# A change to a kernel

A Trainium2 kernel in Tile. Each change is traced through the code before it is run; then its result is given, and at the end why.

## The inputs

From the reference program:

~~~python
D_MODEL = 2048
BATCH = 1
SEQ = 1024
DEPTH = 1
D_MIX = D_MODEL
D_GMLP = D_MIX // 2
D_LRU = D_MIX - D_GMLP
CHUNK = 128
GMLP_HEAD_DIM = 128
N_GMLP_HEADS = D_GMLP // GMLP_HEAD_DIM
LRU_BLOCK = 128
N_LRU_BLOCKS = D_LRU // LRU_BLOCK
CONV_WIDTH = 4
LRU_C = 8.0
D_PLE = 256
EPS = 1e-6
D_IN_PROJ = 3 * D_GMLP + 2 * D_LRU
kernel_name = "hymba_gmlp_rglru_sandwich_ple"
_first_inputs = setup_inputs
_narrow_inputs = setup_inputs
~~~

The reference program's inputs, by name, type and shape:

~~~text
x: float32 [1, 1024, 2048]
p: float32 [1, 1, 1024, 256]
pre_g: float32 [1, 2048]
w_in: float32 [1, 2048, 5120]
gmlp_ln_g: float32 [1, 1024]
gmlp_ln_b: float32 [1, 1024]
gmlp_ws: float32 [1, 8, 128, 128]
gmlp_bs: float32 [1, 8, 128]
conv_w: float32 [1, 4, 1, 1024]
conv_b: float32 [1, 1024]
w_a: float32 [1, 8, 128, 128]
b_a: float32 [1, 8, 128]
w_x: float32 [1, 8, 128, 128]
b_x: float32 [1, 8, 128]
lam: float32 [1, 1024]
gmlp_out_g: float32 [1, 1024]
lru_out_g: float32 [1, 1024]
w_out: float32 [1, 2048, 2048]
post_g: float32 [1, 2048]
w_pe: float32 [1, 256, 2048]
w_pg: float32 [1, 2048, 2048]
~~~

## The kernel

This version passes the check below. Parts that the changes do not touch are left out, as marked.

~~~python
from contextlib import ExitStack
import concourse.bass as bass
import concourse.tile as tile
from concourse import mybir
from concourse.masks import make_identity
from concourse._compat import with_exitstack
F32 = mybir.dt.float32
F32R = mybir.dt.float32r
AF = mybir.ActivationFunctionType
ALU = mybir.AluOpType
P = 128
T = 1024
D = 2048
TH = 512
NH = 8
NC = 4
EPS = 1e-6
N_RAW = 5
N_HL = 3
N_ACT = 32
N_LD = 4
N_H = 10
_COLS = [("pre_g", 16), ("ln_g", 8), ("ln_b", 8), ("conv_w", 32), ("conv_b", 8), ("b_a", 8),
         ("b_x", 8), ("lam", 8), ("gmlp_out_g", 8), ("lru_out_g", 8), ("post_g", 16)]
_OFF = {}
_n = 0
for _name, _w in _COLS:
# ... lines 28 to 41 stand in the diff
    pool = ctx.enter_context(tc.tile_pool(name="work", bufs=1))
    zp = ctx.enter_context(tc.tile_pool(name="zp", bufs=8, space=bass.MemoryType.PSUM))
    dpool = ctx.enter_context(tc.tile_pool(name="spill", bufs=1, space=bass.MemoryType.DRAM))
    HALF = [slice(0, TH), slice(TH, T)]
    load, store = nc.sync, nc.scalar
    def dram(name, *shape):
        return dpool.tile(list(shape), F32, name=name)
    def quarters(name):
        return [[dram(f"{name}{q}_{c}", P, 2, TH) for c in range(NC)] for q in range(4)]
    xn_d, y_d, yn_d, o_d, h_d = (quarters(n) for n in ("xn", "y", "yn", "o", "h"))
    m_d = [[dram(f"m{h}_{j}", P, TH) for j in range(2)] for h in range(NH)]
    pe_d = [dram(f"pe{u}", P, 4, TH) for u in range(NH)]
    def parts(name, n, names):
        return [{k: dram(f"{name}{u}_{k}", P, TH) for k in names} for u in range(n)]
    cv = cpool.tile([P, NCOL], F32, name="cv")
    ones_r = cpool.tile([P, P], F32R, name="ones_r")
    ones = ones_r.bitcast(F32)
    ident = cpool.tile([P, P], F32, name="ident")
    def col(name, i):
        o = _OFF[name] + i
        return cv[:, o:o + 1]
    def t_raw():
        return pool.tile([P, T], F32, tag="raw", bufs=N_RAW, name="w_raw")
    def t_act(name, dtype=F32, shape=(P, 2, TH)):
        return pool.tile(list(shape), dtype, tag="act", bufs=N_ACT, name=name)
    def t_ld(name, shape=(P, 2, TH), dtype=F32):
        return pool.tile(list(shape), dtype, tag="ld", bufs=N_LD, name=name)
    def t_h(name):
        return pool.tile([P, TH], F32, tag="h", bufs=N_H, name=name)
    def t_halo(name):
        return pool.tile([P, TH + 3], F32, tag="h", bufs=N_H, name=name)
    def psum(name="z"):
        return zp.tile([P, TH], F32, tag="z", name=name)
    def sub(out, a, b, engine=None):
        (engine or nc.vector).tensor_tensor(out=out, in0=a, in1=b, op=ALU.subtract)
    def add(out, a, b, engine=None):
        (engine or nc.vector).tensor_tensor(out=out, in0=a, in1=b, op=ALU.add)
    def mul(out, a, b, engine=None):
        (engine or nc.vector).tensor_tensor(out=out, in0=a, in1=b, op=ALU.mult)
    def copy(out, src):
        nc.scalar.activation(out=out, in_=src, func=AF.Copy)
    def split(hi, lo, src):
        copy(hi, src)
        sub(lo, src, hi.bitcast(F32))
    def rsqrt_small(dst, src, n):
        s = cpool.tile([P, n], F32, tag=f"rs_s{n}", bufs=2, name="rs_s")
        nc.scalar.activation(out=s, in_=src, func=AF.Sqrt)
        nc.vector.reciprocal(out=dst, in_=s)
        mul(s, dst, dst)
        mul(s, s, src)
        nc.vector.tensor_scalar(out=s, in0=s, scalar1=-0.5, scalar2=1.5, op0=ALU.mult, op1=ALU.add)
        mul(dst, dst, s)
    def rms_small(accs, n, dst):
        m = dst.shape[1]
        ps = psum("g")
        for j in range(m):
            for i, acc in enumerate(accs):
                nc.tensor.matmul(ps[:, j:j + 1], lhsT=acc[:, j * P:(j + 1) * P], rhs=ones[:, 0:1],
                                 start=i == 0, stop=i == len(accs) - 1)
        v = cpool.tile([P, m], F32, tag=f"rms_v{m}", bufs=2, name="rms_v")
        nc.vector.tensor_scalar(out=v, in0=ps[:, 0:m], scalar1=1.0 / n, scalar2=EPS,
                                op0=ALU.mult, op1=ALU.add)
        rsqrt_small(dst, v, m)
    def spread(src, dst):
# ... lines 106 to 117 stand in the diff
        if first:
            nc.scalar.activation(out=acc, in_=src, func=AF.Square)
        else:
            tmp = t_h("sq") if tmp is None else tmp
            nc.scalar.activation(out=tmp, in_=src, func=AF.Square)
            add(acc, acc, tmp, nc.gpsimd)
    def norm_half(accs, n, name, j):
        small = cpool.tile([P, 4], F32, tag="small", bufs=4, name="small")
        rms_small(accs, n, small)
        dst = t_h(name)
        spread(small, dst)
        return dst
    class Acts:
        def __init__(self, fetch):
            self.fetch, self.made = fetch, {}
        def put(self, v, c, src):
            a = t_act("a" + v + "h", F32R), t_act("a" + v + "l", F32R)
            split(a[0], a[1], src)
            self.made[v, c] = a
        def quarter(self, v, c):
            if (v, c) not in self.made:
                self.put(v, c, self.fetch({"11": 0, "12": 1, "21": 2, "22": 3}[v], c))
        def t12(self, c):
            if ("T1", c) in self.made:
                return
            x11, x12 = self.fetch(0, c), self.fetch(1, c)
            sub(x12, x12, x11)
            x22 = self.fetch(3, c)
# ... lines 146 to 166 stand in the diff
        def __init__(self, w, n, acts, turned=False):
            self.w, self.n, self.acts, self.turned = w, n, acts, turned
        def raw(self, q, j):
            t = t_raw()
            load.dma_start(out=t, in_=self.w[j, q])
            return t
        def hl(self, raw):
            hl = pool.tile([P, 2, T], F32R, tag="hl", bufs=N_HL, name="w_hl")
            split(hl[:, 0], hl[:, 1], raw)
            return hl
        def run(self, pss, v, hl, j, fresh=True):
            m = 8 // self.n
            for i in range(m):
                kp = j * m + i
                a = [x[:, kp % 2] for x in self.acts.made[v, kp // 2]]
                for n, (w, x) in enumerate(((0, 0), (1, 0), (0, 1))):
                    for u, ps in enumerate(pss):
                        if self.turned:
                            l, r = a[x][:, u * P:(u + 1) * P], hl[:, w, i * TH:(i + 1) * TH]
                        else:
                            o = (i * self.n + u) * P
                            l, r = hl[:, w, o:o + P], a[x]
                        nc.tensor.matmul(ps, lhsT=l, rhs=r, start=fresh and kp == 0 and n == 0,
                                         stop=kp == 7 and n == 2, skip_group_check=True)
        def each(self, f, *lists):
            return [f(u, *(x[u] for x in lists)) for u in range(self.n)]
        def chunks(self, j):
            m = 8 // self.n
            return range(j * m // 2, (j * m + m + 1) // 2)
        def set1(self, p1, p2, u2, u4):
            tiles = range(self.n)
            pa = [psum() for _ in tiles]
            a11 = []
            for j in tiles:
                for c in self.chunks(j):
                    self.acts.quarter("11", c)
                a11.append(self.raw(0, j))
                self.run(pa, "11", self.hl(a11[-1]), j)
            self.each(p1, pa)
            pb = [psum() for _ in tiles]
            for j in tiles:
                for c in self.chunks(j):
# ... lines 209 to 239 stand in the diff
                    add(a12, a12, a11)
                    self.run(pa, "T3", self.hl(a11), j)
                    self.run(pb, "22", self.hl(a12), j)
# ... lines 243 to 257 stand in the diff
                self.run(pa, "T3", self.hl(a11), j)
# ... lines 259 to 272 stand in the diff
                self.run(pb, "22", self.hl(a12), j)
            self.each(p3, pb)
    def groups(w, sizes, acts):
        at = 0
        for n in sizes:
            yield at, Group(w[at:at + n], n, acts)
            at += n
    class First1:
        def __init__(self, d, at, done, turned=False):
            self.d, self.at, self.done, self.t = d, at, done, {}
        def p1(self, u, ps):
            self.t[u, 1] = t_h("c11")
            copy(self.t[u, 1], ps)
        def p2(self, u, ps):
            t = self.t[u, 1]
            add(t, t, ps)
            self.done(self.at + u, t)
        def u2(self, u, ps):
            self.t[u, 2] = t_h("u2")
            copy(self.t[u, 2], ps)
            store.dma_start(out=self.d[self.at + u]["u2"], in_=self.t[u, 2])
        def u4(self, u, ps, b):
            t = t_h("u4")
            if b is None:
                copy(t, ps)
            else:
                add(t, self.t[u, 2], b)
            store.dma_start(out=self.d[self.at + u]["u4"], in_=t)
        def run(self, group):
            group.set1(self.p1, self.p2, self.u2, self.u4)
    store.dma_start(out=cv, in_=cols)
    make_identity(nc, ident)
    nc.vector.tensor_scalar(out=ones_r, in0=ident, scalar1=0.0, scalar2=1.0, op0=ALU.mult, op1=ALU.add)
    cs = cpool.tile([P, 8], F32, name="cs")
    ncs = cpool.tile([P, 8], F32, name="ncs")
    def softplus8():
# ... lines 309 to 312 left out
        nc.vector.tensor_scalar(out=z, in0=y, scalar1=2.0, scalar2=None, op0=ALU.add)
# ... lines 314 to 317 left out
        for d in (17, 15, 13, 11, 9, 7, 5, 3, 1):
            mul(q, q, z2)
            nc.vector.tensor_scalar(out=q, in0=q, scalar1=1.0 / d, scalar2=None, op0=ALU.add)
        mul(q, q, z)
        nc.vector.tensor_scalar(out=z2, in0=lam, scalar1=-1.0, scalar2=0.0, op0=ALU.mult, op1=ALU.max)
        nc.vector.scalar_tensor_tensor(out=q, in0=q, scalar=2.0, in1=z2, op0=ALU.mult, op1=ALU.add)
        nc.vector.tensor_scalar(out=cs, in0=q, scalar1=8.0, scalar2=None, op0=ALU.mult)
        nc.vector.tensor_scalar(out=ncs, in0=q, scalar1=-8.0, scalar2=None, op0=ALU.mult)
    pa = []
    we_raw = [t_raw()]
    pr = []
    for k in range(2):
        pr.append(t_act("pr"))
        load.dma_start(out=pr[k], in_=pT[k].rearrange("p (j t) -> p j t", j=2))
        if k == 0:
            load.dma_start(out=we_raw[0], in_=w_e[0])
    for k in range(2):
        pa.append((t_act("pah", F32R), t_act("pal", F32R)))
        split(pa[k][0], pa[k][1], pr[k])
    xr = {}
    accx = [t_act("accx") for _ in range(2)]
    def load_x(q, c):
        xr[q, c] = t_act("xr")
        load.dma_start(out=xr[q, c], in_=xq[q, c])
    def square_x(q, c):
        j = q % 2
        if (q, c) in ((0, 0), (1, 0)):
            nc.scalar.activation(out=accx[j], in_=xr[q, c], func=AF.Square)
        else:
            tmp = t_ld("xsq")
            nc.scalar.activation(out=tmp, in_=xr[q, c], func=AF.Square)
            add(accx[j], accx[j], tmp, nc.gpsimd if j else nc.vector)
    order = [(q, c) for c in range(NC) for q in range(4)]
    rb = []
    def norm_x():
        for j in range(2):
            rb.append(norm_half([accx[j][:, 0], accx[j][:, 1]], D, "rb", j))
    def normed_x(q, c):
        for e in range(2):
            nc.vector.scalar_tensor_tensor(out=xr[q, c][:, e], in0=xr[q, c][:, e],
                                           scalar=col("pre_g", 8 * (q // 2) + 2 * c + e),
                                           in1=rb[q % 2], op0=ALU.mult, op1=ALU.mult)
        store.dma_start(out=xn_d[q][c], in_=xr[q, c])
    for n in range(4):
        if n:
            we_raw.append(t_raw())
            load.dma_start(out=we_raw[n], in_=w_e[n])
        for qc in order[6 * n:6 * n + 6]:
            load_x(*qc)
        hl = pool.tile([P, 2, T], F32R, tag="hl", bufs=N_HL, name="w_hl")
        split(hl[:, 0], hl[:, 1], we_raw[n])
        for qc in order[6 * n:6 * n + 6]:
            square_x(*qc)
        if n == 3:
            norm_x()
        for b in range(4 * n, 4 * n + 4):
            pss = [psum(), psum()]
            for k in range(2):
                o = ((b - 4 * n) * 2 + k) * P
                for i, (w, x) in enumerate(((0, 0), (1, 0), (0, 1))):
                    for j, ps in enumerate(pss):
                        nc.tensor.matmul(ps, lhsT=hl[:, w, o:o + P], rhs=pa[k][x][:, j],
                                         start=k == 0 and i == 0, stop=k == 1 and i == 2)
            for j, ps in enumerate(pss):
                t = t_h("pe")
                copy(t, ps)
                store.dma_start(out=pe_d[b % 8][:, 2 * (b // 8) + j], in_=t)
    softplus8()
    def fetch_x(q, c):
        t = t_ld("xn")
# ... lines 388 to 410 stand in the diff
    class LastV:
        def __init__(self):
            self.u = {}
        def tile_of(self, tb):
            if tb not in gv:
                gv[tb] = t_act("gv")
            return gv[tb]
        def gelu(self, tb, r):
            dst = self.tile_of(tb)[:, r]
            nc.scalar.activation(out=dst, in_=dst, func=AF.Gelu_apprx_tanh)
            nc.vector.bn_stats(out=st[:, tb, r], in_=dst)
        def fetch(self, u):
            for k in ("u2", "u4"):
                self.u[u, k] = t_h(k)
                load.dma_start(out=self.u[u, k], in_=v_d[u][k])
            load.dma_start(out=self.tile_of(u)[:, 0], in_=v_d[u]["c11"])
            self.gelu(u, 0)
        def p7(self, u, ps):
            self.fetch(u)
            add(self.tile_of(u + 4)[:, 1], self.u[u, "u4"], ps)
            self.gelu(u + 4, 1)
        def p74(self, u, ps):
            add(self.tile_of(u)[:, 1], self.u[u, "u2"], ps)
            self.gelu(u, 1)
        def p3(self, u, ps):
            add(self.tile_of(u + 4)[:, 0], self.u[u, "u4"], ps)
            self.gelu(u + 4, 0)
    lv = LastV()
    Group(w_v, 4, ax2, True).set2(lv.p7, lv.p74, lv.p3)
    ws = t_ld("ws", (P, NH, P))
    load.dma_start(out=ws, in_=wsT)
    for h in range(NH):
        nc.gpsimd.affine_select(out=ws[:, h], in_=ws[:, h], compare_op=ALU.is_ge, fill=0.0,
                                base=0, pattern=[[1, P]], channel_multiplier=-1)
    mb = t_ld("mb", (P, NH, P))
    load.dma_start(out=mb, in_=bs.broadcast_to([P, NH * P]).rearrange("p (h t) -> p h t", h=NH))
    for n in range(2):
        ps = psum("g")
        nc.tensor.matmul(ps, lhsT=ones, rhs=ws[:, 4 * n:4 * n + 4, :], start=True, stop=True)
        for h in range(4 * n, 4 * n + 4):
            o = (h - 4 * n) * P
            nc.vector.scalar_tensor_tensor(out=mb[:, h], in0=ps[:, o:o + P], scalar=col("ln_b", h),
                                           in1=mb[:, h], op0=ALU.mult, op1=ALU.add)
    mv = cpool.tile([P, 8, 2], F32, name="mv")
    var = cpool.tile([P, 8], F32, name="var")
    rv = cpool.tile([P, 8], F32, name="rv")
    for tb in range(8):
        nc.vector.bn_aggr(out=mv[:, tb], in_=st[:, tb].rearrange("p a b -> p (a b)"))
    nc.vector.tensor_scalar(out=var, in0=mv[:, :, 1], scalar1=EPS, scalar2=None, op0=ALU.add)
    rsqrt_small(rv, var, 8)
# ... lines 461 to 479 stand in the diff
        cw = [col("conv_w", 4 * b + j) for j in range(4)]
        nc.vector.tensor_scalar(out=xc, in0=xb[:, 3:], scalar1=cw[3], scalar2=col("conv_b", b),
                                op0=ALU.mult, op1=ALU.add)
        for j in (2, 1, 0):
# ... lines 484 to 489 stand in the diff
            wg = cpool.tile([P, 2 * P], F32, tag="wg", bufs=1, name="wg")
            load.dma_start(out=wg, in_=w_ax[b])
            self.wgs = cpool.tile([P, 2, 2 * P], F32R, tag="wgs", bufs=1, name="wgs")
            split(self.wgs[:, 0], self.wgs[:, 1], wg)
            for j, k in enumerate(("c11", "u4")):
                self.xb[j] = t_halo("xb")
                load.dma_start(out=self.xb[j][:, 3:], in_=l_d[b][k])
            self.u2 = t_h("gb")
            load.dma_start(out=self.u2, in_=l_d[b]["u2"])
            nc.vector.memset(self.xb[0][:, 0:3], 0.0)
# ... lines 500 to 509 stand in the diff
            b = self.b
            if j == 0:
                nc.vector.tensor_copy(out=self.xb[1][:, 0:3], in_=self.xb[0][:, TH:TH + 3])
            xc = conv(b, self.xb[j])
# ... lines 514 to 519 stand in the diff
                ps = psum("g")
                for m, (w, x) in enumerate(((wh, xch), (wh, xcl), (wl, xch))):
                    nc.tensor.matmul(ps, lhsT=w, rhs=x, start=m == 0, stop=m == 2)
                nc.scalar.activation(out=dst, in_=ps, func=AF.Sigmoid, bias=col(bias, b))
            th, q = t_h("th"), t_h("q")
            nc.scalar.activation(out=th, in_=r, func=AF.Tanh, scale=cs[:, b:b + 1])
            mul(i, i, xc)
            nc.scalar.activation(out=q, in_=g, func=AF.Sigmoid)
            mul(g, g, q)
            nc.scalar.activation(out=r, in_=r, func=AF.Exp, scale=ncs[:, b:b + 1])
            nc.scalar.activation(out=q, in_=r, func=AF.Square)
            nc.vector.scalar_tensor_tensor(out=th, in0=q, scalar=1.0, in1=th, op0=ALU.add, op1=ALU.mult)
            nc.scalar.activation(out=th, in_=th, func=AF.Sqrt)
            if j == 0:
                nc.vector.memset(th[:, 0:1], 1.0)
            mul(i, i, th)
            nc.vector.tensor_tensor_scan(out=q, data0=r, data1=i,
                                         initial=0.0 if j == 0 else self.carry,
                                         op0=ALU.mult, op1=ALU.add)
            if j == 0:
                self.carry = cpool.tile([P, 1], F32, tag="carry", bufs=2, name="carry")
                nc.vector.tensor_copy(out=self.carry, in_=q[:, TH - 1:TH])
# ... lines 542 to 550 stand in the diff
        def put(self, k):
            def f(u, ps):
# ... lines 553 to 570 stand in the diff
            load.dma_start(out=m, in_=m_d[h][j])
            nc.scalar.activation(out=u, in_=u, func=AF.Gelu_apprx_tanh)
            mul(m, m, u)
            nc.scalar.activation(out=u, in_=g, func=AF.Sigmoid)
            mul(g, g, u)
            mul(m, m, g)
            store.dma_start(out=y_d[2 + j][h // 2][:, h % 2], in_=m)
            add_sq(acc[:, HALF[j]], m, h == 0, u)
        def p1(self, u, ps):
            self.u0 = t_h("u0")
            copy(self.u0, ps)
# ... lines 582 to 601 stand in the diff
        t = t_ld("y")
        if (q, c) in normed:
            load.dma_start(out=t, in_=yn_d[q][c])
            return t
# ... lines 606 to 613 stand in the diff
                                           scalar=col("gmlp_out_g" if i else "lru_out_g", 2 * c + e),
                                           in1=s, op0=ALU.mult, op1=ALU.mult)
        store.dma_start(out=yn_d[q][c], in_=t)
        return t
    acca = acc
    acc = cpool.tile([P, T], F32, tag="acco", name="acco")
    o_u = parts("ou", NH, ("u2", "u4"))
    started = set()
    def done_o(u, q, t, last=None):
        store.dma_start(out=o_d[q][u // 2][:, u % 2], in_=t)
        j = q % 2
        if last is not None:
            sq = t_h("sq")
            nc.scalar.activation(out=sq, in_=t, func=AF.Square)
            last.setdefault(j, []).append(sq)
# ... lines 629 to 634 stand in the diff
    class Last2:
# ... lines 636 to 651 stand in the diff
            t = self.t[u, "u4"]
            add(t, t, ps)
            self.done(self.at + u, 1, t)
        def run(self, group):
            group.set2(self.p7, self.p74, self.p3)
# ... lines 657 to 663 stand in the diff
    def fetch_h(q, c):
        t = t_ld("h")
        if (q, c) in normed_h:
            load.dma_start(out=t, in_=h_d[q][c])
            return t
        normed_h.add((q, c))
        i, j = q // 2, q % 2
# ... lines 671 to 678 stand in the diff
                                           in1=s_o[j], op0=ALU.mult, op1=ALU.mult)
        add(t, t, x, nc.gpsimd)
        store.dma_start(out=h_d[q][c], in_=t)
        return t
    acco = acc
    z_u = parts("zu", NH, ("u2", "u4"))
    def done_z(u, q, t):
        ph = t_ld("ph")
        load.dma_start(out=ph[:, 0], in_=pe_d[u][:, q])
        load.dma_start(out=ph[:, 1], in_=h_d[q][u // 2][:, u % 2])
        nc.scalar.activation(out=t, in_=t, func=AF.Sigmoid)
# ... lines 690 to 695 stand in the diff
    ah2 = Acts(fetch_h)
    for at, g in groups(w_g2, C2, ah2):
        Last2(z_u, at, g.n, done_z).run(g)
def kernel(**inputs):
    import numpy as np
    import concourse.bacc as bacc
    from concourse.bass_utils import run_bass_kernel_spmd
    f = {k: np.asarray(v) for k, v in inputs.items()}
    def units(n1, n2, k1, k2, sizes):
        tiles = []
        at = 0
        for n in sizes:
            m = 8 // n
            for j in range(n):
                kq = []
                for w in (n1, n2):
                    for k in (k1, k2):
                        a = w[k + j * m * P:k + (j + 1) * m * P, at * P:(at + n) * P]
                        kq.append(a.reshape(m, P, n * P).transpose(1, 0, 2).reshape(P, T))
                tiles.append(np.stack(kq))
            at += n
        return np.stack(tiles)
# ... lines 718 to 720 left out
    u, v, ga, xb, gb = (w_in[:, 1024 * i:1024 * (i + 1)] for i in range(5))
    wv = []
    for j in range(4):
        wv.append(np.stack([v[k + 256 * j:k + 256 * (j + 1), n:n + 512].reshape(2, P, 512)
                            .transpose(1, 0, 2).reshape(P, T) for n in (0, 512) for k in (0, 1024)]))
    o_n = (w_out[:, :1024], w_out[:, 1024:], 1024, 0)
    g_n = (w_pg[:, :1024], w_pg[:, 1024:], 0, 1024)
    cols = {
        "pre_g": f["pre_g"][0].reshape(16, P).T,
        "ln_g": f["gmlp_ln_g"][0].reshape(8, P).T,
        "ln_b": f["gmlp_ln_b"][0].reshape(8, P).T,
        "conv_w": f["conv_w"][0].reshape(4, 8, P).transpose(2, 1, 0).reshape(P, 32),
        "conv_b": f["conv_b"][0].reshape(8, P).T,
        "b_a": f["b_a"][0].T,
        "b_x": f["b_x"][0].T,
        "lam": f["lam"][0].reshape(8, P).T,
        "gmlp_out_g": f["gmlp_out_g"][0].reshape(8, P).T,
        "lru_out_g": f["lru_out_g"][0].reshape(8, P).T,
        "post_g": f["post_g"][0].reshape(16, P).T,
    }
    arrays = {
# ... lines 742 to 749 stand in the diff
        "w_g2": units(*g_n, C2),
        "w_e": f["w_pe"][0].reshape(2, P, 4, 4, P).transpose(2, 1, 3, 0, 4).reshape(4, P, T),
        "wsT": f["gmlp_ws"][0].transpose(2, 0, 1),
        "w_ax": np.concatenate([f["w_a"][0], f["w_x"][0]], axis=2),
        "cols": np.concatenate([cols[n] for n, _ in _COLS], axis=1),
        "bs": f["gmlp_bs"][0].reshape(1, NH * P),
    }
    arrays = {k: np.ascontiguousarray(v) for k, v in arrays.items()}
    nc = bacc.Bacc("TRN2", target_bir_lowering=False, num_devices=1, dynamic_dma_scratch_size=1024)
    args = [nc.dram_tensor(k, v.shape, mybir.dt.from_np(v.dtype), kind="ExternalInput").ap()
            for k, v in arrays.items()]
    args.append(nc.dram_tensor("outq", (4, NH, P, TH), F32, kind="ExternalOutput").ap())
    with tile.TileContext(nc) as tc:
        block_kernel(tc, *args)
    r = run_bass_kernel_spmd(nc, [arrays], core_ids=[0])
    out = r.results[0]["outq"].reshape(2, 2, NH, P, TH)
    return np.ascontiguousarray(out.transpose(1, 4, 0, 2, 3).reshape(T, D)).reshape(1, T, D)
~~~

## The check

Each version is built for the chip and then run in the instruction-level simulator with its race detector on. The run must end, and the outputs must be finite and agree with the reference within bounds. A version can fail by a data race, a semaphore race, a deadlock, NaN or inf, wrong values, a read of memory that it has not written, or a refusal by the build. The simulator fills memory that was never written with NaN and refuses most reads of bytes that still belong to an earlier tile. Tile gives a tile its slot at its first write; tiles of one tag take their slots in the order in which the code first writes them, while other ready work may be reordered; a deadlock over slots is found when the kernel is built.

## Change 1, to the kernel above

~~~diff
--- before.py
+++ after.py
@@ -28,14 +28,15 @@
     _OFF[_name] = _n
     _n += _w
 NCOL = _n
-A_V = (4,)
+L1 = (1, 1, 1, 1, 4)
 ONES8 = (1,) * 8
-B1 = (4, 1, 1, 1, 1)
-B2 = (1,) * 6 + (2,)
-C1 = (4, 1, 1, 1, 1)
-C2 = (1,) * 8
+U1 = (2, 1, 1, 1, 1, 2)
+B1 = (4, 4)
+B2 = (2, 1, 1, 1, 1, 2)
+C1 = (4, 4)
+C2 = (2, 1, 1, 1, 1, 1, 1)
 @with_exitstack
-def block_kernel(ctx: ExitStack, tc: tile.TileContext, xq, pT, w_v, w_l, w_u, w_o1, w_o2, w_g1,
+def block_kernel(ctx: ExitStack, tc: tile.TileContext, xq, pT, w_v, w_l1, w_l2, w_u1, w_u2, w_o1, w_o2, w_g1,
                  w_g2, w_e, wsT, w_ax, cols, bs, outq):
     nc = tc.nc
     cpool = ctx.enter_context(tc.tile_pool(name="const", bufs=1))
@@ -106,12 +107,12 @@
         hi = cpool.tile([P, 4], F32R, tag="sp_hi", bufs=2, name="sp_hi")
         lo = cpool.tile([P, 4], F32R, tag="sp_lo", bufs=2, name="sp_lo")
         split(hi, lo, src)
-        dg = t_ld("diag", (P, 2, 4, P), F32R)
         ps = psum("g")
         for i, r in enumerate((hi, lo)):
-            nc.vector.tensor_tensor(out=dg[:, i], in0=ident.unsqueeze(1).broadcast_to([P, 4, P]),
+            dg = pool.tile([P, 4, P], F32R, tag="h", bufs=N_H, name="diag")
+            nc.vector.tensor_tensor(out=dg, in0=ident.unsqueeze(1).broadcast_to([P, 4, P]),
                                     in1=r.bitcast(F32).unsqueeze(2).broadcast_to([P, 4, P]), op=ALU.mult)
-            nc.tensor.matmul(ps, lhsT=ones_r, rhs=dg[:, i].rearrange("p a b -> p (a b)"),
+            nc.tensor.matmul(ps, lhsT=ones_r, rhs=dg.rearrange("p a b -> p (a b)"),
                              start=i == 0, stop=i == 1)
         copy(dst, ps)
     def add_sq(acc, src, first, tmp=None):
@@ -146,21 +147,22 @@
             sub(x22, x22, x12)
             self.put("T2", c, x22)
             self.put("T1", c, x12)
-        def t3(self, c, with22):
+        def t3(self, c):
             if ("T3", c) in self.made:
                 return
             x12, x22 = self.fetch(1, c), self.fetch(3, c)
             sub(x12, x22, x12)
             self.put("T3", c, x12)
-            if with22:
-                self.put("22", c, x22)
-        def t4(self, c):
+        def t34(self, c):
             if ("T4", c) in self.made:
                 return
+            x12, x22 = self.fetch(1, c), self.fetch(3, c)
+            sub(x12, x22, x12)
+            if ("T3", c) not in self.made:
+                self.put("T3", c, x12)
+            self.put("22", c, x22)
             x11, x21 = self.fetch(0, c), self.fetch(2, c)
             sub(x21, x21, x11)
-            x12, x22 = self.fetch(1, c), self.fetch(3, c)
-            sub(x12, x22, x12)
             sub(x21, x21, x12)
             self.put("T4", c, x21)
     class Group:
@@ -209,31 +211,36 @@
                     self.acts.quarter("21", c)
                 self.run(pb, "21", self.hl(self.raw(1, j)), j)
             self.each(p2, pb)
-            pb = [psum() for _ in tiles] if self.n > 1 else None
+            chained = self.n <= 2
+            pb = None if chained else [psum() for _ in tiles]
+            s1 = []
             for j in tiles:
                 for c in self.chunks(j):
                     self.acts.t12(c)
+                x11 = a11[j] if self.n == 1 else self.raw(0, j)
                 a21, a22 = self.raw(2, j), self.raw(3, j)
-                x11 = a11[j] if self.n == 1 else self.raw(0, j)
                 add(a21, a21, a22)
                 sub(a22, a21, x11)
                 self.run(pa, "T2", self.hl(a22), j, False)
-                if pb:
+                if chained:
+                    s1.append(a21)
+                else:
                     self.run(pb, "T1", self.hl(a21), j)
             self.each(u2, pa)
-            if pb:
+            if chained:
+                for j in tiles:
+                    self.run(pa, "T1", self.hl(s1[j]), j, False)
+                self.each(lambda u, ps: u4(u, ps, None), pa)
+            else:
                 self.each(u4, pa, pb)
-            else:
-                self.run(pa, "T1", self.hl(a21), 0, False)
-                self.each(lambda u, ps: u4(u, ps, None), pa)
         def set2(self, p7, p74, p3):
             tiles = range(self.n)
-            pa, pb = [psum() for _ in tiles], []
+            pa = [psum() for _ in tiles]
             if self.n > 2:
                 pb = [psum() for _ in tiles]
                 for j in tiles:
                     for c in self.chunks(j):
-                        self.acts.t3(c, True)
+                        self.acts.t34(c)
                     a11, a21, a12, a22 = (self.raw(q, j) for q in (0, 2, 1, 3))
                     sub(a11, a11, a21)
                     sub(a12, a12, a22, nc.gpsimd)
@@ -243,15 +250,13 @@
                 self.each(p7, pa)
                 self.each(p3, pb)
                 for j in tiles:
-                    for c in self.chunks(j):
-                        self.acts.t4(c)
                     self.run(pa, "T4", self.hl(self.raw(3, j)), j, False)
                 self.each(p74, pa)
                 return
             s3, a22 = [], []
             for j in tiles:
                 for c in self.chunks(j):
-                    self.acts.t3(c, False)
+                    self.acts.t3(c)
                 a11, a21 = self.raw(0, j), self.raw(2, j)
                 sub(a11, a11, a21)
                 s3.append(a11)
@@ -259,14 +264,12 @@
             self.each(p7, pa)
             for j in tiles:
                 for c in self.chunks(j):
-                    self.acts.t4(c)
+                    self.acts.t34(c)
                 a22.append(self.raw(3, j))
                 self.run(pa, "T4", self.hl(a22[-1]), j, False)
             self.each(p74, pa)
             pb = [psum() for _ in tiles]
             for j in tiles:
-                for c in self.chunks(j):
-                    self.acts.quarter("22", c)
                 a12 = self.raw(1, j)
                 sub(a12, a12, a22[j], nc.gpsimd)
                 add(a12, a12, s3[j])
@@ -388,23 +391,18 @@
         load.dma_start(out=t, in_=xn_d[q][c])
         return t
     def first_x(q, c):
-        if q % 2 == 0 and (q, c) in xr:
+        if (q, c) not in normed_xs:
+            normed_xs.add((q, c))
             normed_x(q, c)
-            return xr.pop((q, c))
-        return fetch_x(q, c)
+        return xr[q, c]
+    normed_xs = set()
     ax1 = Acts(first_x)
     v_d, l_d = parts("v", 4, ("c11", "u2", "u4")), parts("l", NH, ("c11", "u2", "u4"))
     u_d = parts("u", NH, ("p7", "p74", "p3"))
     def keep(d):
         return lambda u, t: store.dma_start(out=d[u]["c11"], in_=t)
-    for c in range(NC):
-        ax1.quarter("11", c)
-    for c in range(NC):
-        for q in (1, 3):
-            normed_x(q, c)
-            xr.pop((q, c))
     First1(v_d, 0, keep(v_d)).run(Group(w_v, 4, ax1, True))
-    for at, g in groups(w_l, ONES8, ax1):
+    for at, g in groups(w_l1, L1, ax1):
         First1(l_d, at, keep(l_d)).run(g)
     ax2 = Acts(fetch_x)
     gv, st = {}, cpool.tile([P, 8, 2, 6], F32, name="st")
@@ -461,19 +459,18 @@
     for tb in range(8):
         nc.vector.tensor_scalar(out=gv[tb], in0=gv[tb], scalar1=mv[:, tb, 0:1],
                                 scalar2=rv[:, tb:tb + 1], op0=ALU.subtract, op1=ALU.mult)
-    for j in range(2):
-        for h in range(NH):
-            ps = psum("g")
-            for i in range(4):
-                nc.tensor.matmul(ps[:, i * P:(i + 1) * P],
-                                 lhsT=gv[4 * j + i].rearrange("p a b -> p (a b)")[:, h * P:(h + 1) * P],
-                                 rhs=ws[:, h], start=True, stop=True)
-            m = t_h("m")
-            nc.vector.scalar_tensor_tensor(
-                out=m.rearrange("p (c t) -> p c t", c=4), in0=ps.rearrange("p (c t) -> p c t", c=4),
-                scalar=col("ln_g", h), in1=mb[:, h].unsqueeze(1).broadcast_to([P, 4, P]),
-                op0=ALU.mult, op1=ALU.add)
-            store.dma_start(out=m_d[h][j], in_=m)
+    def mix(h, j):
+        ps = psum("g")
+        for i in range(4):
+            nc.tensor.matmul(ps[:, i * P:(i + 1) * P],
+                             lhsT=gv[4 * j + i].rearrange("p a b -> p (a b)")[:, h * P:(h + 1) * P],
+                             rhs=ws[:, h], start=True, stop=True)
+        m = t_h("m")
+        nc.vector.scalar_tensor_tensor(
+            out=m.rearrange("p (c t) -> p c t", c=4), in0=ps.rearrange("p (c t) -> p c t", c=4),
+            scalar=col("ln_g", h), in1=mb[:, h].unsqueeze(1).broadcast_to([P, 4, P]),
+            op0=ALU.mult, op1=ALU.add)
+        store.dma_start(out=m_d[h][j], in_=m)
     acc = cpool.tile([P, T], F32, tag="acc", name="accb")
     def conv(b, xb):
         xc = t_h("xc")
@@ -484,6 +481,12 @@
             nc.vector.scalar_tensor_tensor(out=xc, in0=xb[:, j:j + TH], scalar=cw[j], in1=xc,
                                            op0=ALU.mult, op1=ALU.add)
         return xc
+    later = []
+    def do_later():
+        todo = later[:]
+        later.clear()
+        for f in todo:
+            f()
     class Lru:
         def __init__(self, b):
             self.b, self.xb, self.q = b, {}, None
@@ -500,10 +503,12 @@
         def p7(self, u, ps):
             self.g1 = t_h("gb")
             add(self.g1, self.xb[1][:, 3:], ps)
+            do_later()
         def p74(self, u, ps):
             add(self.u2, self.u2, ps)
             self.half(0, self.u2)
         def p3(self, u, ps):
+            do_later()
             add(self.xb[1][:, 3:], self.xb[1][:, 3:], ps)
             self.half(1, self.g1)
         def half(self, j, g):
@@ -514,6 +519,9 @@
             xch = pool.tile([P, TH], F32R, tag="h", bufs=N_H, name="xch")
             xcl = pool.tile([P, TH], F32R, tag="h", bufs=N_H, name="xcl")
             split(xch, xcl, xc)
+            later.append(lambda: self.rest(j, g, xc, xch, xcl))
+        def rest(self, j, g, xc, xch, xcl):
+            b = self.b
             r, i = t_h("r"), t_h("i")
             for n, (dst, bias) in enumerate(((r, "b_a"), (i, "b_x"))):
                 wh, wl = self.wgs[:, 0, n * P:(n + 1) * P], self.wgs[:, 1, n * P:(n + 1) * P]
@@ -542,9 +550,6 @@
             mul(q, q, g)
             store.dma_start(out=y_d[j][b // 2][:, b % 2], in_=q)
             add_sq(acc[:, HALF[j]], q, b == 0, th)
-    for at, g in groups(w_l, ONES8, ax2):
-        l = Lru(at)
-        g.set2(l.p7, l.p74, l.p3)
     class FirstU:
         def __init__(self, h):
             self.d = u_d[h]
@@ -553,18 +558,25 @@
                 t = t_h(k)
                 copy(t, ps)
                 store.dma_start(out=self.d[k], in_=t)
+                do_later()
             return f
-    for at, g in groups(w_u, ONES8, ax2):
-        f = FirstU(at)
-        g.set2(f.put("p7"), f.put("p74"), f.put("p3"))
+    for at in range(NH):
+        l, f = Lru(at), FirstU(at)
+        Group(w_l2[at:at + 1], 1, ax2).set2(l.p7, l.p74, l.p3)
+        if at < 2:
+            for h in range(NH):
+                mix(h, at)
+        Group(w_u2[at:at + 1], 1, ax2).set2(f.put("p7"), f.put("p74"), f.put("p3"))
+    do_later()
     s_b = [norm_half([acc[:, c]], D // 2, "s_b", j) for j, c in enumerate(HALF)]
     acc = cpool.tile([P, T], F32, tag="acc", name="acca")
     class LastU:
         def __init__(self, h):
-            self.h, self.t, self.m = h, {}, []
-            for k in ("p74", "p7", "p3"):
-                self.t[k] = t_h(k)
-                load.dma_start(out=self.t[k], in_=u_d[h][k])
+            self.h = h
+        def part(self, k):
+            t = t_h(k)
+            load.dma_start(out=t, in_=u_d[self.h][k])
+            return t
         def gated(self, j, u, g):
             h = self.h
             m = t_h("m")
@@ -582,20 +594,19 @@
         def p2(self, u, ps):
             add(self.u0, self.u0, ps)
         def u2(self, u, ps):
-            g = self.t["p74"]
+            g = self.part("p74")
             add(g, g, ps)
             self.gated(0, self.u0, g)
         def u4(self, u, ps, b):
-            u1, g1 = self.t["p3"], self.t["p7"]
+            u1, g1 = self.part("p3"), self.part("p7")
             add(g1, g1, ps)
             add(u1, u1, ps)
             self.gated(1, u1, g1)
     ax3 = Acts(fetch_x)
-    for at, g in groups(w_u, ONES8, ax3):
-        for c in range(NC):
-            ax3.quarter("11", c)
-        l = LastU(at)
-        g.set1(l.p1, l.p2, l.u2, l.u4)
+    for at, g in groups(w_u1, U1, ax3):
+        ls = [LastU(at + n) for n in range(g.n)]
+        each = [lambda n, *a, k=k: getattr(ls[n], k)(n, *a) for k in ("p1", "p2", "u2", "u4")]
+        g.set1(*each)
     s_a = {}
     normed = set()
     def fetch_y(q, c):
@@ -606,8 +617,6 @@
         normed.add((q, c))
         load.dma_start(out=t, in_=y_d[q][c])
         i, j = q // 2, q % 2
-        if i and j not in s_a:
-            s_a[j] = norm_half([acca[:, HALF[j]]], D // 2, "s_a", j)
         s = s_a[j] if i else s_b[j]
         for e in range(2):
             nc.vector.scalar_tensor_tensor(out=t[:, e], in0=t[:, e],
@@ -629,6 +638,8 @@
             return
         add_sq(acc[:, HALF[j]], t, j not in started)
         started.add(j)
+    for j in range(2):
+        s_a[j] = norm_half([acca[:, HALF[j]]], D // 2, "s_a", j)
     ay1 = Acts(fetch_y)
     for at, g in groups(w_o1, B1, ay1):
         First1(o_u, at, lambda u, t: done_o(u, 0, t)).run(g)
@@ -636,16 +647,17 @@
         def __init__(self, d, at, n, done):
             self.at, self.done = at, done
             self.t = {}
-            for u in range(n):
-                for k in ("u4", "u2"):
-                    self.t[u, k] = t_h(k)
-                    load.dma_start(out=self.t[u, k], in_=d[at + u][k])
+            self.d = d
+        def part(self, u, k):
+            t = self.t[u, k] = t_h(k)
+            load.dma_start(out=t, in_=self.d[self.at + u][k])
+            return t
         def p7(self, u, ps):
             t = t_h("c22")
-            add(t, self.t[u, "u4"], ps)
+            add(t, self.part(u, "u4"), ps)
             self.done(self.at + u, 3, t)
         def p74(self, u, ps):
-            t = self.t[u, "u2"]
+            t = self.part(u, "u2")
             add(t, t, ps)
             self.done(self.at + u, 2, t)
         def p3(self, u, ps):
@@ -657,7 +669,7 @@
     ay2 = Acts(fetch_y)
     last_sq = {}
     for at, g in groups(w_o2, B2, ay2):
-        last = last_sq if at == 6 else None
+        last = last_sq if at + g.n == NH else None
         Last2(o_u, at, g.n, lambda u, q, t: done_o(u, q, t, last)).run(g)
     s_o = {}
     normed_h = set()
@@ -671,8 +683,6 @@
         x = t_ld("x2")
         load.dma_start(out=x, in_=xq[q, c])
         load.dma_start(out=t, in_=o_d[q][c])
-        if j not in s_o:
-            s_o[j] = norm_half([acco[:, HALF[j]], *last_sq[j]], D, "s_o", j)
         for e in range(2):
             nc.vector.scalar_tensor_tensor(out=t[:, e], in0=t[:, e],
                                            scalar=col("post_g", 8 * i + 2 * c + e),
@@ -690,6 +700,8 @@
         mul(t, t, ph[:, 0])
         add(t, t, ph[:, 1])
         store.dma_start(out=outq[q, u], in_=t)
+    for j in range(2):
+        s_o[j] = norm_half([acco[:, HALF[j]], *last_sq[j]], D, "s_o", j)
     ah1 = Acts(fetch_h)
     for at, g in groups(w_g1, C1, ah1):
         First1(z_u, at, lambda u, t: done_z(u, 0, t)).run(g)
@@ -742,8 +754,10 @@
         "xq": f["x"][0].T.reshape(2, 4, 2, P, 2, TH).transpose(0, 4, 1, 3, 2, 5).reshape(4, 4, P, 2, TH),
         "pT": f["p"][0, 0].T.reshape(2, P, T),
         "w_v": np.stack(wv),
-        "w_l": units(xb, gb, 0, 1024, ONES8),
-        "w_u": units(u, ga, 0, 1024, ONES8),
+        "w_l1": units(xb, gb, 0, 1024, L1),
+        "w_l2": units(xb, gb, 0, 1024, ONES8),
+        "w_u1": units(u, ga, 0, 1024, U1),
+        "w_u2": units(u, ga, 0, 1024, ONES8),
         "w_o1": units(*o_n, B1),
         "w_o2": units(*o_n, B2),
         "w_g1": units(*g_n, C1),
~~~

### Trace

1. The hunks in order.
   - Group sizes: new `L1`, `U1`, `B1`, `B2`, `C1`, `C2`; `w_l` and `w_u` become `w_l1/w_l2/w_u1/w_u2`.
   - `spread`: `dg` moves from tag "ld" to tag "h", one tile per part.
   - `Acts`: `t3` loses `with22`; `t34` makes T3, 22 and T4.
   - `Group.set1`: chained form for `n <= 2`, `s1` list, `x11` loaded earlier. `set2`: uses `t34`, and drops `quarter("22")`.
   - `first_x`: norms on first use and returns `xr[q, c]` for all four quarters; the loops that normed and popped q = 1, 3 go.
   - `mix` becomes a function; `later`/`do_later`; `Lru.half` is cut into `half` and `rest`; Lru and FirstU alternate.
   - `LastU` and `Last2` load their parts late; `s_a` and `s_o` are made before their groups.
   - Host arrays get the new names.

2. Host names. `units(xb, gb, 0, 1024, L1)` walks 1+1+1+1+4 = 8 units, U1 and both B tuples sum to 8, and C2 is 2+6 = 8. The new argument order in `block_kernel` (w_v, w_l1, w_l2, w_u1, w_u2) equals the order of the dict. `groups` slices by the same sizes. This closes.

3. `spread`. `dg` is [P, 4, P] at 4 bytes, 2048 bytes per partition. The "h" tag already holds `t_halo` tiles of 515 × 4 = 2060 bytes, so the slot does not grow. The matmul rhs is 512 columns, one bank. Before `spread`, `dst = t_h(name)` has no write yet, so `dg` takes slots first and `copy(dst, ps)` takes one after. Both are freed by the matmuls. This closes.

4. `set1` with n = 2. Raw tiles: x11, a21, a22 for j = 0, then the same for j = 1. Held across is only `s1[0]`; with the second trio that is 4 of 5. PSUM: pa 2 and pb 2. The second stage adds T1 onto pa after `u2` has copied it, so u4 = T2 part + T1 part, as the former n = 1 form did. For n = 1, a11, a21, a22 are three raw tiles. This closes.

5. `set2` with n = 2. `s3` holds 2, `a22` holds 2, a12 for j = 0 makes 5 of 5; after its split, `s3[0]`, `a22[0]` and a12 are free before the next a12. "22" is now put by `t34` in the loop before its `run(pb, "22", ...)`. For "ld" with `fetch_h`: x12 and x22 are loaded, x22 ends at its put, then x12, x11, x21 and the `x2` helper make 4 of 4. This closes.

6. `Lru`. In `rest(0)`, run from `p3`, tag "h" holds xb[1], u2 (as g), g1, xc, xch, xcl, r, i, th, q: 10 of 10, provided that xb[0] has ended; its last read is the conv and the halo copy in `half(0)`. In `rest(1)`, run after FirstU's first store, the count is t, g1, xc, xch, xcl, r, i, th, q: 9. `carry` is written in rest(0) and read in rest(1), which runs later in the code. `wgs` has one buffer, and rest(1) reads it before the next `Lru` writes it. This closes.

7. `first_x`. Who writes `xn_d[q][c]` before `fetch_x` reads it for `ax2`? `quarter("11")` norms q = 0, `quarter("21")` norms q = 2, `t12` norms q = 1 and 3, each once by `normed_xs`. Could `sub(x12, x12, x11)` in place on `xr[1, c]` spoil a later reader? `t12` returns early once T1 is made and no other path fetches q = 1. Values hold.

8. The same hunk changes where the sources live. `load_x` does `xr[q, c] = t_act("xr")`, tag "act", `N_ACT = 32`. Formerly q = 1 and 3 came back through `fetch_x`, that is `t_ld("xn")`, tag "ld". Now x12 and x22 are "act" tiles. Does everything fit in 32?
   - Before the v group: pr (2), pah/pal (4) and accx (2) have ended; 16 xr remain.
   - After "11" for c = 0..3: 16 + 8 = 24.
   - After "21" for c = 0..3: 32 at most; the four xr[2, c] end, leaving 28 (11: 8, 21: 8, xr of q = 0, 1, 3: 12).
   - n = 4 turned: `m = 2`, `chunks(j)` is {j}, so `t12` runs for c = 0, 1, 2, 3.

9. Hand run of `t12`. The sequence is `sub(x12, x12, x11)`, the sub on x22, put T2 from x22, put T1 from x12.
   - c = 0: xr[0,0] ends, 27; T2 adds 2, 29; xr[3,0] ends, 28; T1 adds 2, 30; xr[1,0] ends, 29.
   - c = 1: 28, 30, 29, 31, then 30.
   - c = 2: 29, 31, 30, 32, then 31.
   - c = 3: 30, 32, 31, then T1 high makes 32, and T1 low wants a 33rd slot.

   T1 low is written by `sub(lo, src, hi.bitcast(F32))`, and src is xr[1,3], itself an "act" tile that this very instruction reads. Its slot cannot be released before the write.

10. Can one of the other 31 end first? They are all the "11", "21" and "T2" pairs plus the T1 tiles made so far. `ax1` is shared by the v group and by every group of `groups(w_l1, L1, ax1)`, and each `set1` reads 11, 21, T2 and T1. The last reader is the final l group of size 4.

    Could the scheduler run those later reads early? The v group's third `pb` (4 banks) waits for the T1 tile of c = 3. Even with v's `pa` freed after `u2`, four banks remain. The chained l groups keep each `pa` until T1 is added, and that needs the same missing tile. So four small l groups at most could open, and the last l group, which comes after them in tag "z", never gets its banks. No "11" or "21" tile finishes, and T2 is in the same position.

11. Did the former version avoid this? There x12 was an "ld" tile at that point, so the 32 finished operands filled the tag exactly, and xr[0,3] had ended at the sub. The count agrees with the constant 32; the change adds one live "act" tile at the last put.

12. Remaining places. `LastU` and `Last2` write their tiles at the load just before use, which lowers "h" pressure. `s_a` and `s_o` are made outside the groups, so no "g" bank is wanted while `pa` and `pb` hold all eight in B1 or C1. `last_sq` is filled by the last group, `at + g.n == NH`. For n = 2 it appends two per half, and `rms_small` sums them all. These close.

13. Weighing. The only open fault is step 9: T1 low of chunk 3 needs a slot that only its own completion, or matmuls behind it, can free. It holds on any order and depends on no timing. The forecast is a deadlock over slots of tag "act", found when the kernel is built, before any value is computed.

Verdict before the run: it deadlocks (chance of passing: 4 in 100).

### Result

The version deadlocked.

~~~text
DeadlockException: Deadlock detected!
Tile wg_3782 (needed by I-3783, InstDMACopy from kernel.py::494) is waiting for a slot of tag 'wg' (without tag= or offset=, a tile's tag is its name) of pool 'const' (bufs=1); all of that tag's slots are held by wg_3427.
Tile wgs_3429 (needed by I-3430, InstActivation from kernel.py::83) is waiting for a slot of tag 'wgs' (without tag= or offset=, a tile's tag is its name) of pool 'const' (bufs=1); all of that tag's slots are held by wgs_3076.
Tile xn_2572 (needed by I-2573, InstDMACopy from kernel.py::391) is waiting for a slot of tag 'ld' of pool 'work' (bufs=4); all of that tag's slots are held by xn_2482, xn_2484, xn_2497, xn_2570.
Tile aT1l_1332 (needed by I-1334, InstTensorTensor from kernel.py::77) is waiting for a slot of tag 'act' of pool 'work' (bufs=32); all of that tag's slots are held by a11h_776, a11h_812, a11h_848, a11h_884, a11l_777, a11l_813, a11l_849, a11l_885, a21h_1004, a21h_1040, a21h_932, a21h_968, a21l_1005, a21l_1041, a21l_933, a21l_969, aT1h_1097, aT1h_1175, aT1h_1253, aT1h_1331, aT1l_1098, aT1l_1176, aT1l_1254, aT2h_1093, aT2h_1171, aT2h_1249, aT2h_1327, aT2l_1094, aT2l_1172, aT2l_1250, aT2l_1328, xr_425.
Tile w_hl_1554 (needed by I-1555, InstActivation from kernel.py::83) is waiting for a slot of tag 'hl' of pool 'work' (bufs=3); all of that tag's slots are held by w_hl_1370, w_hl_1491, w_hl_1521.
Tile w_raw_1714 (needed by I-1715, InstDMACopy from kernel.py::173) is waiting for a slot of tag 'raw' of pool 'work' (bufs=5); all of that tag's slots are held by w_raw_1552, w_raw_1584, w_raw_1615, w_raw_1617, w_raw_1682.
If the tiles on a line above must be live at the same time, raise bufs= for their tag or give some of them another tag.
  line 776, in kernel: with tile.TileContext(nc) as tc:
~~~

## Trying a fix

Step 9 found it: aT1l_1332 is T1 low of chunk 3, refused by tag act (bufs=32), whose holders include xr_425, the source xr[1, 3]. The other tags' lines follow from it. A repair must give x12 a slot outside act; tag ld has room.

~~~diff
--- before.py
+++ after.py
@@ -395,5 +395,5 @@
             normed_xs.add((q, c))
             normed_x(q, c)
-        return xr[q, c]
+        return fetch_x(q, c) if q == 1 else xr[q, c]
     normed_xs = set()
     ax1 = Acts(first_x)
~~~

With q = 1 reloaded from xn_d, each t12 ends xr[0, c] and xr[1, c] before its puts and xr[3, c] after T2. From 28 the tag reaches 29, 30, 31 and finally 32 of 32. Tag ld carries one xn tile per chunk against four slots; the reload waits for the store. The main risk is a later fault hidden by this one: the Lru halves fill tag h to 10 of 10. Recounted, it fits, so a pass is likely. Chance of passing: 83 in 100.

The patched version passed the check.

The pass confirms the cause and that no further fault stops this version in the check; it was not run on a chip. The patch cures the fault, giving up the resident reuse of quarter 1: four reloads wait for their stores. Writing `t12`'s difference into a fresh `t_ld` tile is another, untested place. The forecast's "10 of 10" is false: `xch` and `xcl` end before `th` and `q`, so at most 8 of those tiles are live at once. The try's "must" is too strict: a larger `bufs` for "act", which the message names, would also give the missing slot if SBUF has the room.

## Why change 1 failed

A slot is free only after its tile's last access, so an instruction cannot write another tile into the slot of a tile that it still reads. The code and the message bear this out. Before the change, `first_x` reloaded the odd quarters through `fetch_x`, so the source of T1 lay in "ld" and the finished operands could fill "act" exactly.

On a chip. The build stops while the instructions are being ordered, so no program exists and nothing reaches a chip.

The trace in hindsight. Step 9 decided it; its running count and step 10's reason why no operand can end stand.

Step 11, "xr[0,3] had ended at the sub", is false: formerly `xr[0, 3]` ended earlier, after its normed store and its put in `quarter("11")`, and `t12` got x11 through `fetch_x` in "ld".

Step 12, "appends two per half", is false: Last2 delivers q = 3, 2, 1 for two units, so j = 0 gets 2 and j = 1 gets 4.

Step 6's "10 of 10" and "9" overcount: `xch` and `xcl` are last read by the matmuls before `th` and `q` are written, so at most 8 and 7 are live. In code order the peaks are 7 and 6, since `mul(i, i, xc)` ends `xc` before the first write of `q`.

Step 5's "`x2` helper" and "4 of 4" are false: `ah1` has already put every (q, c) in `normed_h`, so `fetch_h` under `ah2` only reloads, and x12, x11 and x21 make 3.

Step 10's "third `pb`" is the second `pb` of `set1`; its argument is not touched.

Step 4's "u4 = T2 part + T1 part" leaves out the "11" product, which `pa` already held when T2 was added.

The patched version's pass agrees with step 13 that this was the only open fault; the wrong counts hid no second one that this check finds.

To carry over. When a change returns a resident tile where a reload from another tag stood, recount the resident tile's tag chunk by chunk up to the last write, including the source that write still reads.
